# A change to a kernel

A Trainium2 kernel in raw Bass. Each change is traced through the code before it is run; then its result is given, and at the end why.

## The inputs

From the reference program:

~~~python
D_MODEL = 1024
BATCH = 1
SEQ = 256
DEPTH = 2
CHUNK = 64
Q_BLOCK = 128
HEAD_DIM = 64
ROPE_DIM = HEAD_DIM // 4
ROPE_THETA = 500000.0
RMS_EPS = 1e-6
A_HEADS = D_MODEL // (2 * HEAD_DIM)
A_WIDTH = A_HEADS * HEAD_DIM
B_HEADS = D_MODEL // (4 * HEAD_DIM)
B_QK_WIDTH = B_HEADS * 2 * HEAD_DIM
B_VDIM = 2 * HEAD_DIM
B_WIDTH = B_HEADS * B_VDIM
C_WIDTH = D_MODEL // 2
CONV_W = 3
D_HEADS = D_MODEL // (2 * HEAD_DIM)
D_WIDTH = D_HEADS * HEAD_DIM
D_LEFT_CHUNKS = 8
D_BAND = (D_LEFT_CHUNKS + 1) * CHUNK
REL_CLIP = 128
X_HEADS = 4
X_HEAD_DIM = D_MODEL // X_HEADS
N_MEM = 256
D_FF = 2816
N_EVEN = (DEPTH + 1) // 2
N_ODD = DEPTH // 2
EVEN_SIZES = (A_WIDTH, A_WIDTH, A_WIDTH, A_HEADS, B_QK_WIDTH, B_QK_WIDTH, B_WIDTH)
ODD_SIZES = (C_WIDTH, C_WIDTH, C_WIDTH, D_WIDTH, D_WIDTH, D_WIDTH)
EVEN_IN = 3 * A_WIDTH + A_HEADS + 2 * B_QK_WIDTH + B_WIDTH
ODD_IN = 3 * C_WIDTH + 3 * D_WIDTH
EVEN_MIX = A_WIDTH + B_WIDTH
ODD_MIX = C_WIDTH + D_WIDTH
RET_HEADS = 4
def setup_inputs(seed=0):
    out = dict(first_inputs(seed))
    for name, value in second_inputs(seed + 1).items():
        if name != "x":
            out[name + "_2"] = value
    return out
def setup_inputs(seed=0):
    import zlib
    import numpy as np
    out = dict(_drawn_inputs(seed))
    spreads = {}
    factors = {'odd_qk_gains': 8.0,
     'x_qk_gains': 4.244,
     'gla_b_a_2': 17.194,
     'ffn_post_norm_2': 2.785,
     'ffn_pre_norm_2': 3.062,
     'gla_w_a2_2': 2.703,
     'mix_norm_2': 2.764}
    for name, (base, spread) in spreads.items():
        noise = np.random.default_rng([zlib.crc32(name.encode()), seed]).standard_normal(out[name].shape)
        drawn = base * np.exp(spread * noise) if base else spread * noise
        out[name] = jnp.asarray(drawn.astype(out[name].dtype))
    for name, factor in factors.items():
        out[name] = (out[name] * factor).astype(out[name].dtype)
    return out
~~~

## The kernel

This version passes the check below. Parts that the changes do not touch are left out, as marked.

~~~python
from collections import namedtuple
from contextlib import ExitStack
import numpy as np
import concourse.bass as bass
from concourse import mybir
F32 = mybir.dt.float32
F32R = mybir.dt.float32r
I32 = mybir.dt.int32
ALU = mybir.AluOpType
ACT = mybir.ActivationFunctionType
AX = mybir.AxisListType
P = 128
T = 256
D = 1024
KB = D // P
# ... lines 16 to 18 left out
TRI = 3 * P
# ... lines 20 to 27 left out
class Progress:
    def __init__(self):
        self.split = self.evac = self.chain = 0
        self.sums = self.at = None
class Counts:
    def __init__(self):
        self.norm = 0
        self.gen = 0
# ... lines 36 to 41 stand in the diff
        self.conv = 0
Unit = namedtuple("Unit", "raw half k0 nk first last out mode src need slot free held")
PARTIAL = ("xo0a", "xo1a", "mixout0a", "mixout2a", "mixout1a", "mixout3a")
VALUES = ("av", "bv", "dv", "rv", "ev", "gv")
Linear = namedtuple("Linear", "u0 u1 o0 o1")
def gain_columns():
    at, n = {}, 0
# ... lines 49 to 52 left out
        at[name] = n
        n += width
    return at, n
def plan_stream(io):
    loads, units, outs, lin = [], [], [], {}
    slot, holder = 0, [None] * RING
    def add(name, chunks, rows, mode, src, need, frees=lambda c: OTHER, width=CW, row0=0, turn=0):
# ... lines 60 to 80 left out
    def cols(w, c0, n):
# ... lines 82 to 88 left out
    def project(w, *parts):
# ... lines 90 to 137 left out
def build(nc, io, out):
# ... lines 139 to 155 left out
    with ExitStack() as ctx:
        def sb(name, shape, dt=F32):
            return ctx.enter_context(nc.sbuf_tensor(name, shape, dt))
        def sem(name):
            return ctx.enter_context(nc.semaphore(name))
# ... lines 161 to 170 left out
        t1 = sb("t1", [P, KB, T])
        t2 = sb("t2", [P, KB, T])
        keep = sb("keep", [P, 16, T])
        prob = sb("prob", [P, 3, 2, T])
        probT = sb("probT", [P, 2, 2, T])
        gains = sb("gains", [P, NG])
        mats = sb("mats", [P, 7, P])
# ... lines 178 to 181 left out
        rstd = sb("rstd", [P, 2, T])
        wa2 = sb("wa2", [P, 512])
        pos = sb("pos", [P, T], I32)
# ... lines 185 to 191 stand in the diff
        wide = ctx.enter_context(nc.psum_tensor("wide", [P, 4, 512], F32))
        raw_in = [sem(f"raw_in{i}") for i in range(RING)]
        w_hi_ready, w_lo_ready, unit_done = sem("w_hi_ready"), sem("w_lo_ready"), sem("unit_done")
        gate_evac, out_evac = sem("gate_evac"), sem("out_evac")
        hn_hi_ready, hn_lo_ready = sem("hn_hi_ready"), sem("hn_lo_ready")
        mn_hi_ready, mn_lo_ready = sem("mn_hi_ready"), sem("mn_lo_ready")
        silu_done, hid_mul, hid_hi_ready, hid_lo_ready = sem("silu_done"), sem("hid_mul"), sem("hid_hi_ready"), sem("hid_lo_ready")
        squares_added = sem("squares_added")
        squares, sums_done, std_done, normed = sem("squares"), sem("sums_done"), sem("std_done"), sem("normed")
# ... lines 201 to 207 stand in the diff
        masks_in, pos_in, lam_in, wa_in, tables_in = (
            sem("masks_in"), sem("pos_in"), sem("lam_in"), sem("wa_in"), sem("tables_in"))
        gate_step = sem("gate_step")
        gates_spread, gates_masked, gates_plain = sem("gates_spread"), sem("gates_masked"), sem("gates_plain")
        rope_step = sem("rope_step")
        lam_step = sem("lam_step")
        conv_done = sem("conv_done")
        ret_s, ret_p, ret_o, ret_meaned, ret_silu = sem("ret_s"), sem("ret_p"), sem("ret_o"), sem("ret_meaned"), sem("ret_silu")
        ret_squared, ret_gated, ret_sums, ret_std, ret_normed = (
            sem("ret_squared"), sem("ret_gated"), sem("ret_sums"), sem("ret_std"), sem("ret_normed"))
        gla_mm, gla_dve, gla_act = sem("gla_mm"), sem("gla_dve"), sem("gla_act")
        values_meaned, kv_done, states_done, outs_done = (
            sem("values_meaned"), sem("kv_done"), sem("states_done"), sem("outs_done"))
        outs_squared, outs_gated, outs_sums, outs_std, outs_normed = (
            sem("outs_squared"), sem("outs_gated"), sem("outs_sums"), sem("outs_std"), sem("outs_normed"))
        final_out = sem("final_out")
        inverted = sem("inverted")
        keys_sq, keys_added, keys_scaled, keys_sums, keys_std = (
            sem("keys_sq"), sem("keys_added"), sem("keys_scaled"), sem("keys_sums"), sem("keys_std"))
        query_sq, query_sums, query_std = sem("query_sq"), sem("query_sums"), sem("query_std")
        band_in, band_masked = sem("band_in"), sem("band_masked")
# ... lines 229 to 240 left out
        def lower(a):
            return flat(a)[:, 0:TRI]
        triangle, chunked = keep[:, 8, 0:P], lower(keep[:, 10:12, :])
        rope_c, rope_s = keep[:, 12:13, :], keep[:, 13:14, :]
        dil_bias, chunked_odd = lower(work[:, 4:6, :]), lower(work[:, 40:42, :])
        ret_c, ret_sn = work[:, 0:1, :], work[:, 1:2, :]
        dil_c, dil_sn = work[:, 2:3, :], work[:, 3:4, :]
# ... lines 248 to 253 left out
        def gate_bias(h):
            home = work[:, 8:16, :] if h < 4 else keep[:, 4:8, :] if h < 6 else gates_hid
            n = h if h < 4 else h % 2
            return flat(home)[:, TRI * n:TRI * n + TRI]
        def pair_of(a, m):
            return flat(a)[:, 2 * TRI * m:2 * TRI * (m + 1)].rearrange("p (h c) -> p h c", h=2)
        def gate_pair(m):
            return pair_of(work[:, 8:16, :], m) if m < 2 else pair_of(keep[:, 4:8, :] if m < 3 else gates_hid, 0)
        def both(a):
            return a.unsqueeze(1).to_broadcast([P, 2, TRI])
        def slot_pair(m):
            return prob[:, :, :, :].rearrange("p a b t -> p (a b t)")[:, 2 * TRI * (m % 2):2 * TRI * (m % 2 + 1)]\
                .rearrange("p (h c) -> p h c", h=2)
        def slot_turned(n):
            return lower(probT[:, n % 2, :, :])
        def half(a, h):
            return work[64 * (h % 2):64 * (h % 2) + 64, a + h // 2, :]
        def attention(kind):
            q0, k0, bias, v, out0 = {"A": (16, 20, gate_pair, vals(32, 4), 0), "B": (24, 28, lambda m: both(chunked), vals(36, 4), 4),
                                     "D": (16, 20, band_pair, vals(36, 4), 4), "E": (28, 32, lambda m: both(dil_bias), vals(40, 4), 0)}[kind]
            def heads(m):
# ... lines 275 to 278 left out
        def order(s):
            c = Counts()
            def span(*names):
                return [i for name in names for i in range(lin[name].u0, lin[name].u1)]
            def project(*names):
                s.project(span(*names))
            def rms(gain=None):
# ... lines 286 to 290 left out
            def head(src, nb, per, gain, before=(), after=()):
                s.head_norm(c, src, nb, per, gain, before, after)
                c.head += 1
# ... lines 294 to 299 left out
            def att(kind, between, final=False):
                s.attend(c, kind, between, final)
                c.att += 8
                c.pv += 4 if kind == "B" else 8
# ... lines 304 to 312 stand in the diff
            for n in range(2):
                rms("x")
                s.ffn_up(2 * n, n, c, GC[f"ln{n}3"])
# ... lines 316 to 318 left out
                rms("x")
                memk = span(f"memk{n}")
                if n == 0:
                    project("af")
                    s.forget_gates(c)
                    project("aq")
                    s.forget_sums(c)
                    project("ak")
                    s.gate_biases(c)
                    project("av")
                    head(work[:, 16:24, :], 8, 64, ["even"] * 4 + [("even", 1)] * 4, memk[0:2], memk[2:5])
# ... lines 330 to 336 stand in the diff
                    split_cat(4, 8)
                else:
                    project("cb", "cc")
                    s.band_bias(range(0, 2))
                    project("ch")
                    s.band_bias(range(2, 4))
                    s.conv(span("dq", "dk"))
                    c.conv += 1
                    project("dv")
                    memv, half = span("memv1"), span("mixout1a")
                    head(work[:, 16:24, :], 8, 64, ["odd"] * 4 + [("odd", 1)] * 4, memk[0:4], memk[4:8])
# ... lines 348 to 352 left out
                rms("x")
                s.cross_attend(c, n, span(f"xq{n}"), span(f"xo{n}a"))
                c.att, c.pv, c.group, c.fill = c.att + 4, c.pv + 4, c.group + 4, c.fill + 1
                residual(f"xo{n}b", 1.0, f"ln{n}4")
                rms("x")
                s.ffn_up(2 * n + 1, None, c, None)
                residual(f"down{2 * n + 1}", 0.5, f"ln{n + 1}0" if n == 0 else "pre0")
            for n in range(2):
                rms("x")
                s.ffn_up(4 + 2 * n, None, c, None)
                residual(f"down{4 + 2 * n}", 0.5, f"mix{n}")
# ... lines 364 to 373 stand in the diff
                    gr = span("gr")
                    s.gla_gates(span("gk") + gr[0:2])
                    s.gla_scores(gr[2:8])
                    s.gla_heads(c, span("gv"), span("mixout3a"))
                c.fill += 1
                residual(f"mixout{2 + n}", 1.0, f"post{n}")
                rms("x")
                s.ffn_up(5 + 2 * n, None, c, None)
                residual(f"down{5 + 2 * n}", 0.5, "pre1" if n == 0 else None)
            rms()
# ... lines 384 to 389 left out
        def wait_free(eng, o):
            if o >= BANKS:
                kind, n = freed[o - BANKS]
                eng.wait_ge((gate_evac, hid_mul, out_evac)[kind], n)
# ... lines 394 to 403 left out
        wants_column = [any(u.mode == "T" and u.src == "hn" and u.need == g for u in units) for g in range(14)]
        rcol = small[:, 46:48]
        r_vmean, r_gate, r_squares, r_rstd = small[:, 0:8], work[:, 24:28, :], t1[:, 0:4, :], t2[:, 0:4, :]
        g_q, g_k, g_v = work[:, 16:20, :], work[:, 20:24, :], vals(32, 8)
        g_kdec, g_kdecT = t1[:, 0:4, :], t1[:, 4:8, :]
        g_scores = prob[:, 0:2, :, :].rearrange("p s a t -> p (s a t)").rearrange("p (h n q) -> p h n q", h=4, n=4)
        carry = keep[:, 8:12, :]
        g_state = work[:, 4:16, :].rearrange("p (n h) e -> p n h e", n=3)
        g_decay, g_vmean = small[:, 0:16], small[:, 16:24]
        g_gate, g_squares, g_rstd = work[:, 24:32, :], t1[:, 0:4, :], t2[:, 4:8, :]
        nmax = small[:, 16:22].rearrange("p (s q) -> p s q", s=3)
# ... lines 415 to 420 stand in the diff
        query_rstd = small[:, 50:58].rearrange("p (h q) -> p h q", h=4)
        x_gain = small[:, 58:62]
# ... lines 423 to 428 left out
        def _(sp):
            sp.dma_start(gains[:, :], io["gains"]).then_inc(const_in, 16)
            sp.dma_start(x[:, :, :], io["x"].rearrange("(k p) t -> p k t", p=P)).then_inc(x_in, 16)
            for r, (src, nk, width) in enumerate(loads):
                if r == 1:
                    sp.dma_start(mats[:, :, :], io["mats"]).then_inc(mats_in, 16)
                    sp.dma_start(colc[:, :], io["cols"]).then_inc(mats_in, 16)
                if r >= RING:
                    sp.wait_ge(w_lo_ready, last_of_load[r - RING] + 1)
                sp.dma_start(raw[:, r % RING, 0:nk, 0:width], src).then_inc(raw_in[r % RING], 16)
            for k in range(0, KB, 2):
                sp.wait_ge(normed, KB * MEM_NORMS + k + 2)
                sp.dma_start(out.rearrange("(k p) t -> p k t", p=P)[:, k:k + 2, :], t1[:, k:k + 2, :]).then_inc(final_out, 16)
            sp.wait_ge(final_out, 16 * KB // 2)
        @block.tensor
        def _(pe):
            s = Stages()
            state = Progress()
            def lead_pair(i):
                pair = [(n, units[n], w_hi[:, units[n].slot], w_lo[:, units[n].slot], out_ap(units[n].out)) for n in (i, i + 1)]
# ... lines 449 to 463 left out
            def unit(i):
# ... lines 465 to 492 left out
                else:
# ... lines 494 to 496 left out
                    pair, t = u.slot - u.half, u.half
# ... lines 498 to 509 left out
            def take(ids):
                for i in ids:
                    if isinstance(i, tuple):
                        continue
                    unit(i)
                    if units[i].last:
                        state.evac = freed[units[i].out][1]
# ... lines 517 to 531 left out
            def rms(i, column):
# ... lines 533 to 537 left out
            def ffn_up(f, n, c, gain):
                l = lin[f"up{f}"]
                for j, i in enumerate(range(l.u0, l.u1)):
                    unit(i)
                    if n is not None and j == 11:
                        pe.wait_ge(squares_added, 7 * (c.norm + 1))
                        nc.tensor.matmul(wide[:, 1, 0:T], ones, t1[:, 0, :], start=True, stop=True).then_inc(sums_done, 1)
            def head_norm(c, src, nb, per, gain, before, after):
                take(before)
                pe.wait_ge(gates_masked, 8)
                pe.wait_ge(head_sq, c.head + 1)
                m = ones64 if per == 64 else ones
                for b in range(nb // 2):
                    mm = nc.tensor.matmul(wide[:, b, :], m, t1[:, 2 * b:2 * b + 2, :].rearrange("p b t -> p (b t)"),
# ... lines 552 to 569 stand in the diff
                def score(m):
                    if kind in "BE" and m < 2:
                        pe.wait_ge(rot_added, c.rot - 2 + 2 * m)
                    if m:
                        pe.wait_ge(biased, c.att + 2 * m)
                    for j, (q, k) in enumerate(heads(m)):
                        nc.tensor.matmul(wide[:, j, 0:P], q[:, 0:P], k[:, 0:P], start=True, stop=True)
                    for j, (q, k) in enumerate(heads(m)):
                        nc.tensor.matmul(wide[:, j, P:TRI], q[:, P:T], k, start=True, stop=True).then_inc(scores, 1)
                def turn(m, j, n):
                    pe.wait_ge(probs, c.att + 2 * m + 2)
                    if c.pv + n:
                        pe.wait_ge(turned_copied, c.pv + n)
# ... lines 583 to 586 left out
                def weigh(m):
                    vs = values(m)
                    n, size = len(vs) * m, P // len(vs)
                    pe.wait_ge(turned_copied, c.pv + n + len(vs))
                    if c.group + m:
                        pe.wait_ge(att_out, c.group + m)
# ... lines 593 to 595 left out
                    for j, v in enumerate(vs):
                        nc.tensor.matmul(o[j][:, P:T], v[:, 1, :], slot_turned(n + j)[:, T:TRI], start=False, stop=True)\
                            .then_inc(attended, 1)
                pe.wait_ge(head_std, c.head)
                pe.wait_ge(head_normed, c.head)
# ... lines 601 to 614 left out
            def cross_attend(c, n, xq, xo):
# ... lines 616 to 621 left out
                def score(h):
                    pe.wait_ge(out_evac, freed[units[xq[2 * h + 1]].out][1])
                    if h == 0:
                        pe.wait_ge(keys_scaled, n + 1)
                    if h >= 2:
                        pe.wait_ge(biased, c.att + h - 1)
# ... lines 628 to 635 left out
                    if h >= 2:
                        pe.wait_ge(att_out, c.group + h - 1)
# ... lines 638 to 642 left out
                def turn(h):
                    pe.wait_ge(probs, c.att + h + 1)
                    pe.wait_ge(turned_copied, c.pv + h)
# ... lines 646 to 733 left out
            def gla_gates(between):
                pe.wait_ge(wa_in, 16)
                pe.wait_ge(out_evac, freed[lin["gq"].o0][1])
# ... lines 737 to 740 left out
            def gla_scores(between):
# ... lines 742 to 754 left out
            def gla_heads(c, gv, mo):
                def products(h):
                    pe.wait_ge(out_evac, freed[units[gv[2 * h + 1]].out][1])
# ... lines 758 to 760 left out
                    for n in range(3):
                        p0 = 64 * (n % 2)
# ... lines 763 to 803 left out
                sums(3)
                take(mo[4:8])
            s.setup, s.rms, s.residual, s.ffn_up, s.project, s.write_out = setup, rms, residual, ffn_up, take, write_out
# ... lines 807 to 813 stand in the diff
        @block.scalar
        def _(act):
            s = Stages()
            state = Progress()
            def link(ins):
                state.chain += 1
                ins.then_inc(act_chain, 1)
                act.wait_ge(act_chain, state.chain)
            def split_after(i):
                while state.split < len(units) and (units[state.split].free or 0) <= i + 1:
                    n, u = state.split, units[state.split]
# ... lines 825 to 830 left out
            def take(ids):
                for i in ids:
                    if isinstance(i, tuple):
                        cat_split(state.at, range(*i))
                        continue
                    if units[i].last:
                        state.evac = freed[units[i].out][1]
                    if name_of[i] == "rv":
                        ret_value_means(i)
                    split_after(i)
# ... lines 841 to 859 left out
            def square(k):
                nc.scalar.activation(t1[:, k, :], x[:, k, :], ACT.Square).then_inc(squares, 1)
            def first_fill(gain):
# ... lines 863 to 871 left out
                nc.scalar.activation(rope_s, hidf[:, 0:1, :], ACT.Sin).then_inc(rope_step, 1)
                nc.scalar.activation(hidf[:, 1:2, :], hidf[:, 0:1, :], ACT.Sin, scale=0.5).then_inc(rope_step, 1)
            def rms(i, column):
# ... lines 875 to 879 left out
            def residual(c, name, scale, gain):
# ... lines 881 to 884 left out
                for n in range(l.u0, l.u1):
# ... lines 886 to 888 left out
                    if u.last:
                        act.wait_ge(out_evac, freed[u.out][1])
# ... lines 891 to 920 left out
            def cat_split(c, blocks):
# ... lines 922 to 932 left out
            def head_norm(c, src, nb, per, gain, before, after):
# ... lines 934 to 948 left out
            def attend(c, kind, between, final):
# ... lines 950 to 981 left out
            def cross_attend(c, n, xq, xo):
# ... lines 983 to 1002 left out
                def copy_turned(h):
                    act.wait_ge(turned, c.pv + h + 1)
                    if h >= 2:
                        act.wait_ge(attended, c.pv + h - 1)
                    nc.scalar.activation(probT[:, h % 2, :, :], wide[:, 2, :].rearrange("p (k q) -> p k q", k=2),
                                         ACT.Copy).then_inc(turned_copied, 1)
                def high_out(h):
                    act.wait_ge(att_out, c.group + h + 1)
# ... lines 1011 to 1054 left out
            def ret_gate(c):
                act.wait_ge(out_evac, state.evac)
                nc.scalar.activation(r_gate, r_gate, ACT.Silu).then_inc(ret_silu, 1)
                logs()
            def retention(c, half):
# ... lines 1060 to 1080 left out
                stats(2)
                high_out(2)
                take(half[4:6])
# ... lines 1084 to 1090 stand in the diff
                b = t2[:, 0:4, :]
                logs()
                act.wait_ge(gla_dve, 1)
# ... lines 1094 to 1098 left out
                nc.scalar.activation(t1[:, 4:8, :], b, ACT.Exp, scale=1.0 / 16.0).then_inc(gla_act, 1)
                nc.scalar.activation(work[:, 4:8, :], b, ACT.Exp, scale=-1.0 / 16.0).then_inc(gla_act, 1)
                take(between[2:4])
                act.wait_ge(gla_dve, 3)
                nc.scalar.activation(work[:, 0:4, :], work[:, 0:4, :], ACT.Exp, scale=1.0 / 16.0).then_inc(gla_act, 1)
# ... lines 1104 to 1106 left out
            def gla_scores(between):
# ... lines 1108 to 1112 left out
                act.wait_ge(out_evac, state.evac)
# ... lines 1114 to 1149 left out
                stats(3)
                high_out(3)
                take(mo[4:8])
# ... lines 1153 to 1159 stand in the diff
            s.gate_biases = gate_biases
            order(s)
        @block.vector
        def _(dve):
            s = Stages()
            state = Progress()
            def link(ins):
                state.chain += 1
                ins.then_inc(dve_chain, 1)
                dve.wait_ge(dve_chain, state.chain)
# ... lines 1170 to 1178 left out
            def take(ids):
                for i in ids:
                    if isinstance(i, tuple):
                        cat_split(state.at, range(*i))
                        continue
                    u, name = units[i], name_of[i]
                    dve.wait_ge(unit_done, i + 1)
                    ps = out_ap(u.out)
                    if name == "af":
                        ins = nc.vector.tensor_tensor(forget_z(0), ps[0:8], rstd[0:8, 0, :], ALU.mult)
                    elif name == "ga":
                        ins = nc.vector.tensor_tensor(t2[96:128, 6, :], ps[96:128], rstd[96:128, 0, :], ALU.mult)
                    elif name in PARTIAL:
                        k = u.out - lin[name].o0
                        ins = nc.vector.tensor_tensor(x[:, k, :], x[:, k, :], ps, ALU.add)
                    elif u.src == "mn":
                        ins = nc.vector.tensor_copy(dest_ap(i), ps)
                    elif u.mode == "F":
                        ins = nc.vector.tensor_tensor(dest_ap(i), ps, rstd[:, 0, :], ALU.mult)
                    elif name == "rv":
                        n = 2 * (i - lin[name].u0)
                        dve.wait_ge(ret_meaned, n + 2)
                        for e in range(2):
                            ins = nc.vector.tensor_scalar(dest_ap(i)[:, P * e:P * e + P], ps[:, P * e:P * e + P],
                                                          r_vmean[:, n + e:n + e + 1], rcol[:, u.half:u.half + 1],
                                                          ALU.subtract, ALU.mult)
                    elif name == "gv":
                        n = i - lin[name].u0
                        dve.wait_ge(values_meaned, n + 1)
                        ins = nc.vector.tensor_scalar(dest_ap(i), ps, g_vmean[:, n:n + 1], rcol[:, u.half:u.half + 1],
                                                      ALU.subtract, ALU.mult)
                    else:
                        ins = nc.vector.tensor_scalar(dest_ap(i), ps, rcol[:, u.half:u.half + 1], None, ALU.mult)
                    ins.then_inc(out_evac, 1)
                    state.evac = freed[u.out][1]
                    split_after(i)
# ... lines 1215 to 1256 left out
            def rms(i, column):
# ... lines 1258 to 1262 left out
            def cat_split(c, blocks):
# ... lines 1264 to 1267 left out
            def residual(c, name, scale, gain):
                l, later = lin[name], []
                if name in ("xo0b", "xo1b", "mixout0", "mixout2", "mixout1", "mixout3"):
                    dve.wait_ge(out_evac, freed[l.o0 - 1][1])
                for n in range(l.u0, l.u1):
                    u = units[n]
                    if u.last:
                        k = u.out - l.o0
                        dve.wait_ge(unit_done, n + 1)
                        if u.src == "hid":
                            link(nc.vector.scalar_tensor_tensor(hidf[:, k % 2, :], out_ap(u.out), scale, rstd[:, 0, :],
                                                                ALU.mult, ALU.mult))
                            nc.vector.tensor_tensor(x[:, k, :], x[:, k, :], hidf[:, k % 2, :], ALU.add).then_inc(out_evac, 1)
                        else:
                            nc.vector.tensor_tensor(x[:, k, :], x[:, k, :], out_ap(u.out), ALU.add).then_inc(out_evac, 1)
# ... lines 1283 to 1290 left out
                dve.wait_ge(out_evac, freed[l.o1 - 1][1])
            def ffn_up(f, n, c, gain):
# ... lines 1293 to 1310 left out
                for ch in range(FF // CW):
# ... lines 1312 to 1319 left out
                    if n is not None and ch == 3:
# ... lines 1321 to 1325 left out
                        for k in range(9):
                            if k < 8:
                                nc.vector.scalar_tensor_tensor(t1[:, k, :], keep[:, k, :], gains[:, gain + k:gain + k + 1],
# ... lines 1329 to 1331 left out
            def head_norm(c, src, nb, per, gain, before, after):
                take(before)
                dve.wait_ge(head_std, c.head + 1)
                if not before:
                    dve.wait_ge(head_sq, c.head + 1)
                for b in range(nb):
                    ins = nc.vector.scalar_tensor_tensor(src[:, b, :], src[:, b, :], gain_col(gain[b]), t2[:, b, :],
# ... lines 1339 to 1357 stand in the diff
                per = 1 if kind == "B" else 2
                state.at = c
                def bias(m):
                    dve.wait_ge(scores, c.att + 2 * m + 2)
                    if m >= 2:
                        dve.wait_ge(turned, c.pv + per * (m - 1))
                    p = slot_pair(m)
                    link(nc.vector.scalar_tensor_tensor(p, wide[:, 0:2, 0:TRI], 0.125, bias_of(m), ALU.mult, ALU.add))
                    nc.vector.tensor_reduce(pair_nmax[:, m % 2, :, 0], p[:, :, 0:P], AX.X, ALU.max, negate=True).then_inc(biased, 1)
                    nc.vector.tensor_reduce(pair_nmax[:, m % 2, :, 1], p[:, :, P:TRI], AX.X, ALU.max, negate=True).then_inc(biased, 1)
                def normalise(m):
                    dve.wait_ge(expd, c.att + 2 * m + 2)
                    p, r = slot_pair(m), pair_rinv[:, m % 2]
                    link(nc.vector.reciprocal(r, pair_rsum[:, m % 2]))
                    if kind != "B":
                        for qt, cols in enumerate((slice(0, P), slice(P, TRI))):
                            nc.vector.tensor_tensor(p[:, :, cols], p[:, :, cols],
                                                    r[:, :, qt:qt + 1].to_broadcast([P, 2, P + P * qt]), ALU.mult).then_inc(probs, 1)
                    else:
                        nc.vector.tensor_scalar(rinv_lam, r[:, 1, :], neg_lam, None, ALU.mult)
                        nc.vector.tensor_scalar(p[:, 0, 0:P], p[:, 0, 0:P], r[:, 0, 0:1], None, ALU.mult)
                        nc.vector.tensor_scalar(p[:, 0, P:TRI], p[:, 0, P:TRI], r[:, 0, 1:2], None, ALU.mult).then_inc(probs, 1)
                        dve.wait_ge(probs, c.att + 2 * m + 1)
# ... lines 1381 to 1383 left out
                def copy_out(m):
                    dve.wait_ge(attended, c.pv + per * (m + 1))
                    nc.vector.tensor_copy(cat[:, out0 + m, :], wide[:, 3, 0:T]).then_inc(att_out, 1)
# ... lines 1387 to 1414 left out
            def cross_attend(c, n, xq, xo):
                def bias(h):
# ... lines 1417 to 1421 left out
                    if h == 3:
                        dve.wait_ge(turned, c.pv + 1)
                    if h >= 2:
                        dve.wait_ge(probs, g - 1)
                    for qt in range(2):
                        ins = nc.vector.scalar_tensor_tensor(prob[:, g % 3, qt, :], wide[:, h % 2, T * qt:T * qt + T],
                                                             query_rstd[:, h, qt:qt + 1], key_rstd[:, h, :], ALU.mult, ALU.mult)
                    link(ins)
                    nc.vector.tensor_reduce(nmax[:, g % 3, :], prob[:, g % 3, :, :], AX.X, ALU.max, negate=True)\
                        .then_inc(biased, 1)
# ... lines 1432 to 1535 left out
            def gla_gates(between):
# ... lines 1537 to 1554 left out
            def gla_scores(between):
                dve.wait_ge(out_evac, state.evac)
# ... lines 1557 to 1561 left out
                nc.vector.tensor_tensor(g_k, g_k, work[:, 4:8, :], ALU.mult).then_inc(gla_dve, 1)
# ... lines 1563 to 1565 left out
                for r in range(2):
                    rows = slice(64 * r, 64 * r + 64)
                    ins = nc.vector.tensor_tensor(g_scores[rows, :, r::2, :].rearrange("p h c q -> p (h c) q"),
# ... lines 1569 to 1572 left out
            def gla_heads(c, gv, mo):
# ... lines 1574 to 1585 left out
                def scaled(h):
                    dve.wait_ge(outs_std, h + 1)
                    dve.wait_ge(outs_gated, h + 1)
                    nc.vector.tensor_tensor(cat[:, 2 * h:2 * h + 2, :], cat[:, 2 * h:2 * h + 2, :],
                                            g_rstd[:, h:h + 1, :].to_broadcast([P, 2, T]), ALU.mult).then_inc(outs_normed, 1)
# ... lines 1591 to 1603 left out
                cat_split(c, [4, 5])
                take(mo[0:2])
                gated(3)
                take(mo[2:4])
                scaled(3)
                cat_split(c, [6, 7])
# ... lines 1610 to 1615 stand in the diff
            s.cross_keys, s.cross_attend = cross_keys, cross_attend
            order(s)
        @block.gpsimd
        def _(pool):
            s = Stages()
            def add_squares(i):
                for k in range(1, 8):
# ... lines 1623 to 1625 left out
                    nc.gpsimd.tensor_tensor(t1[:, 0, :], t1[:, 0, :], t1[:, k, :], ALU.add).then_inc(squares_added, 1)
            def setup():
                pool.dma_start(prob[:, 0, 0, :], io["lam"].partition_broadcast(P)).then_inc(lam_in, 16)
# ... lines 1629 to 1643 left out
            def residual(c, name, scale, gain):
                add_squares(c.norm)
                if name == "down2":
                    pool.wait_ge(unit_done, lin[name].u1)
                    pool.dma_start(work[:, 40:42, :], io["masks"][:, 2:4, :]).then_inc(band_in, 16)
                    pool.dma_start(work[:, 8:14, :], io["band"][:, 0:6, :]).then_inc(band_in, 16)
                    pool.dma_start(keep[:, 8:14, :], io["band"][:, 6:12, :]).then_inc(band_in, 16)
                if name == "down4":
                    pool.wait_ge(unit_done, lin[name].u1)
                    pool.dma_start(work[:, 0:4, :], io["rotations"]).then_inc(tables_in, 16)
                    pool.dma_start(work[:, 4:6, :], io["masks"][:, 4:6, :]).then_inc(tables_in, 16)
                    pool.dma_start(keep[:, 8:16, :], io["decay"]).then_inc(tables_in, 16)
            def gla_gates(between):
                nc.gpsimd.memset(carry, 1.0).then_inc(pool_chain, 1)
                pool.wait_ge(pool_chain, 2)
                nc.gpsimd.memset(carry.rearrange("p h t -> p (h t)").rearrange("p (c j) -> p c j", j=64)[:, :, 0:1], 0.0)\
                    .then_inc(pool_chain, 1)
# ... lines 1661 to 1667 stand in the diff
TWO_PI = 2.0 * float(np.pi)
TWO_PI_PARTS = (6.28125, 1014 * 2.0 ** -19, TWO_PI - 6.28125 - 1014 * 2.0 ** -19)
ROUND = 1.5 * 2.0 ** 23
def constants():
    f32 = np.float32
    p = np.arange(P)
    mats = np.zeros((P, 7, P), f32)
    mats[:, 0] = np.eye(P)
# ... lines 1676 to 1685 stand in the diff
    cols = np.zeros((P, 4), f32)
# ... lines 1687 to 1693 stand in the diff
    count = ((q >= k) & (q - k <= 128)) * 1.0 + ((q >= k) & ((q - k) % 4 == 0)) + ((q >= k) & ((q - k) % 16 == 0))
    kinds = [np.where(q >= k, f32(0), off), np.where(q // 64 >= k // 64, f32(0), off),
             np.where(count > 0, np.log(np.maximum(count, 1.0)), off)]
    masks = np.zeros((P, 6, T), f32)
    for i, m in enumerate(kinds):
        masks[:, 2 * i:2 * i + 2].reshape(P, 2 * T)[:, 0:TRI] = np.concatenate([m[0:P, 0:P], m[P:T, 0:P], m[P:T, P:T]], axis=1)
# ... lines 1700 to 1708 left out
    rot = np.stack([np.cos(ret), np.sin(ret), np.cos(dil), np.sin(dil)], axis=1).astype(f32)
# ... lines 1710 to 1755 left out
~~~

## The check

Each version is built for the chip and then run in the instruction-level simulator with its race detector on. The run must end, and the outputs must be finite and agree with the reference within bounds. A version can fail by a data race, a semaphore race, a deadlock, NaN or inf, wrong values, a read of memory that it has not written, or a refusal by the build. The simulator fills memory that was never written with NaN and refuses most reads of bytes that still belong to an earlier tile. The race detector takes semaphore waits and drains, with what follows from them, as order. Queue order serves between TensorE's matmuls and transposes, except in the row-tile case below; on another engine it does not order a compute instruction's write after an earlier compute instruction's read, whatever the distance. It also counts as data races, when nothing orders them, two engines on one PSUM bank and 32-partition quadrant, reads included; two matmuls from different row tiles of one tiling mode into one bank and quadrant; and two Pool instructions in which different Q7 cores both read or both write the same 16 partitions, the cores being counted from each operand's start partition. A wait on an engine's compute instruction covers its earlier compute instructions. Most reads of SBUF or PSUM bytes last written under another tensor's name are refused, padding included.

## Change 1, to the kernel above

~~~diff
--- before.py
+++ after.py
@@ -36,6 +36,7 @@
         self.fill = 0
         self.head = 0
         self.rot = 0
+        self.rope = 0
         self.att = 0
         self.pv = 0
         self.group = 0
@@ -185,7 +186,7 @@
         with nc.sbuf_tensor("hid_hi", [P, HB, T], F32R) as hid_hi, nc.sbuf_tensor("hid_lo", [P, HB, T], F32R) as hid_lo:
             pass
         work = sb("work", [P, 2 * HB, T])
-        ident, ones, ones64, perm_rope, perm_ret = (mats[:, i, :] for i in range(5))
+        ident, ones, ones64, perm_ret = (mats[:, i, :] for i in (0, 1, 2, 4))
         key_before = mats[:, 5, 0:64]
         eps_col, rope_freq = colc[:, 0:1], colc[:, 1:2]
         acc = ctx.enter_context(nc.psum_tensor("acc", [P, BANKS, 512], F32))
@@ -201,7 +202,7 @@
         const_in, mats_in, mem_in, x_in = sem("const_in"), sem("mats_in"), sem("mem_in"), sem("x_in")
         dve_chain, act_chain, pool_chain = sem("dve_chain"), sem("act_chain"), sem("pool_chain")
         head_sq, head_sums, head_std, head_normed = sem("head_sq"), sem("head_sums"), sem("head_std"), sem("head_normed")
-        rot_done, rot_added = sem("rot_done"), sem("rot_added")
+        rot_done, rot_added, rot_in = sem("rot_done"), sem("rot_added"), sem("rot_in")
         scores, biased, expd, probs, turned, turned_copied = (
             sem("scores"), sem("biased"), sem("expd"), sem("probs"), sem("turned"), sem("turned_copied"))
         attended, att_out = sem("attended"), sem("att_out")
@@ -304,9 +305,13 @@
                 c.group += 4
             def split_cat(a, b):
                 s.cat_split(c, range(a, b))
-            def rotate(src, perm, cs, sn, between=()):
-                s.rotate(c, src, perm, cs, sn, between)
+            def rotate(src, cs, sn, between=()):
+                s.rotate(c, src, cs, sn, between)
                 c.rot += 4
+            def rope(src, cs, sn, between=()):
+                s.rope(c, src, cs, sn, between)
+                c.rot += 4
+                c.rope += 1
             s.setup()
             s.first_fill(GC["ln00"])
             c.gen += 1
@@ -330,7 +335,7 @@
                     att("A", deal(memk[5:8] + span("bq", "bk"), 1, 1, 1, 1, 1, 0, 1, 1, 0, 1, 1, 0, 1, 1, 0))
                     bv, memv, half = span("bv"), span("memv0"), span("mixout0a")
                     head(work[:, 24:32, :], 8, 64, [("even", 2)] * 4 + [("even", 3)] * 4, bv[0:2], bv[2:4] + memv[0:2])
-                    rotate(work[:, 24:32, :], perm_rope, rope_c, rope_s, memv[2:4])
+                    rope(work[:, 24:32, :], rope_c, rope_s, memv[2:4])
                     att("B", [[memv[4:6], memv[6:8], [(0, 4)]], [half[0:1], half[1:2], []], [half[2:3], [], []],
                               [half[3:4], [], []], [half[4:5], [], []]])
                     head(cat[:, 4:8, :], 4, 128, ["subln"] * 4, half[5:6], half[6:8])
@@ -364,10 +369,10 @@
                 rms("x")
                 if n == 0:
                     project("eq", "ek")
-                    rotate(work[:, 28:36, :], perm_rope, dil_c, dil_sn, span("ev"))
+                    rope(work[:, 28:36, :], dil_c, dil_sn, span("ev"))
                     att("E", deal(span("rq", "rk", "rg"), 1, 1, 1, 1, 1, 0, 1, 1, 0, 1, 1, 0, 1, 1, 1), final=True)
                     s.ret_gate(c)
-                    rotate(work[:, 16:24, :], perm_ret, ret_c, ret_sn, span("rv"))
+                    rotate(work[:, 16:24, :], ret_c, ret_sn, span("rv"))
                     s.retention(c, span("mixout2a"))
                 else:
                     project("ga", "gq")
@@ -415,6 +420,7 @@
         rsum = small[:, 22:28].rearrange("p (s q) -> p s q", s=3)
         rinv = small[:, 28:34].rearrange("p (s q) -> p s q", s=3)
         rinv_lam = small[:, 34:36]
+        rope_q, rope_k = prob[:, 0:2, :, :].rearrange("p a b t -> p (a b) t"), probT[:, :, :, :].rearrange("p a b t -> p (a b) t")
         pair_nmax, pair_rsum, pair_rinv = (small[:, n:n + 8].rearrange("p (s h q) -> p s h q", s=2, h=2) for n in (0, 8, 16))
         key_sq = [work[:, 24:32, :], work[:, 8:16, :]]
         key_sum, key_rstd = work[:, 32:36, :], work[:, 36:40, :]
@@ -552,18 +558,16 @@
                                           start=True, stop=True)
                 mm.then_inc(head_sums, 1)
                 take(after)
-            def rotate(c, src, perm, cs, sn, between):
-                if c.rot == 0:
-                    pe.wait_ge(head_normed, c.head)
-                else:
-                    pe.wait_ge(out_evac, state.evac)
-                    pe.wait_ge(biased, c.att)
-                    pe.wait_ge(turned_copied, c.pv)
-                    pe.wait_ge(att_out, c.group)
+            def rope(c, src, cs, sn, between):
+                take(between)
+            def rotate(c, src, cs, sn, between):
+                pe.wait_ge(out_evac, state.evac)
+                pe.wait_ge(biased, c.att)
+                pe.wait_ge(turned_copied, c.pv)
+                pe.wait_ge(att_out, c.group)
                 for n, b in enumerate((0, 2, 1, 3)):
-                    pe_rot = nc.tensor.matmul(wide[:, n, :], perm, src[:, 2 * b:2 * b + 2, :].rearrange("p b t -> p (b t)"),
-                                              start=True, stop=True)
-                    pe_rot.then_inc(rot_done, 1)
+                    nc.tensor.matmul(wide[:, n, :], perm_ret, src[:, 2 * b:2 * b + 2, :].rearrange("p b t -> p (b t)"),
+                                     start=True, stop=True).then_inc(rot_done, 1)
                 take(between)
             def attend(c, kind, between, final):
                 heads, _, values, _ = attention(kind)
@@ -807,7 +811,7 @@
             s.conv, s.band_bias = take, lambda pairs: None
             s.first_fill = s.cat_split = s.forget_gates = s.forget_sums = s.cross_keys = lambda *a: None
             s.cross_attend, s.gate_biases = cross_attend, gate_biases
-            s.head_norm, s.rotate, s.attend = head_norm, rotate, attend
+            s.head_norm, s.rotate, s.rope, s.attend = head_norm, rotate, rope, attend
             s.retention, s.ret_gate = retention, lambda c: None
             s.gla_gates, s.gla_scores, s.gla_heads = gla_gates, gla_scores, gla_heads
             order(s)
@@ -1084,7 +1088,18 @@
                 stats(3)
                 high_out(3)
                 take(half[6:8])
-            def rotate(c, src, perm, cs, sn, between):
+            def rope(c, src, cs, sn, between):
+                act.wait_ge(attended, c.pv)
+                if c.rope:
+                    act.wait_ge(out_evac, state.evac)
+                else:
+                    act.wait_ge(head_normed, c.head)
+                for b, home in ((0, rope_q), (4, rope_k)):
+                    for p0 in (0, 64):
+                        for to, at in ((p0, p0 + 8), (p0 + 8, p0)):
+                            act.dma_start(home[to:to + 8], src[at:at + 8, b:b + 4, :]).then_inc(rot_in, 16)
+                take(between)
+            def rotate(c, src, cs, sn, between):
                 take(between)
             def gla_gates(between):
                 z, e, l = t1[:, 0:4, :], t1[:, 4:8, :], t1[:, 4:8, :]
@@ -1153,7 +1168,7 @@
             s.setup, s.rms, s.residual, s.ffn_up, s.project, s.first_fill = setup, rms, residual, ffn_up, take, first_fill
             s.cat_split, s.head_norm, s.attend, s.forget_gates = cat_split, head_norm, attend, forget_gates
             s.cross_keys, s.cross_attend = cross_keys, cross_attend
-            s.ret_gate, s.gla_gates, s.gla_scores, s.rotate = ret_gate, gla_gates, gla_scores, rotate
+            s.ret_gate, s.gla_gates, s.gla_scores, s.rotate, s.rope = ret_gate, gla_gates, gla_scores, rotate, rope
             s.retention, s.conv = retention, take
             s.gla_heads = gla_heads
             s.band_bias = s.write_out = s.forget_sums = lambda *a: None
@@ -1339,19 +1354,25 @@
                                                          ALU.mult, ALU.mult)
                 ins.then_inc(head_normed, 1)
                 take(after)
-            def rotate(c, src, perm, cs, sn, between):
-                if c.rot == 0:
-                    dve.wait_ge(head_normed, c.head)
-                else:
+            def spin(pair, turned_pair, shifted, cs, sn):
+                nc.vector.tensor_tensor(turned_pair, shifted, sn.to_broadcast([P, 2, T]), ALU.mult)
+                link(nc.vector.tensor_tensor(pair, pair, cs.to_broadcast([P, 2, T]), ALU.mult))
+                nc.vector.tensor_tensor(pair, pair, turned_pair, ALU.add).then_inc(rot_added, 1)
+            def rope(c, src, cs, sn, between):
+                if c.rope:
                     dve.wait_ge(tables_in, 16 * 3)
                     dve.wait_ge(out_evac, state.evac)
+                dve.wait_ge(rot_in, 128 * (c.rope + 1))
+                for b in (0, 2, 1, 3):
+                    home = (rope_q if b < 2 else rope_k)[:, 2 * (b % 2):2 * (b % 2) + 2, :]
+                    spin(src[:, 2 * b:2 * b + 2, :], t1[:, 2 * b:2 * b + 2, :], home, cs, sn)
+                take(between)
+            def rotate(c, src, cs, sn, between):
+                dve.wait_ge(tables_in, 16 * 3)
+                dve.wait_ge(out_evac, state.evac)
                 for n, b in enumerate((0, 2, 1, 3)):
-                    pair, turned_pair = src[:, 2 * b:2 * b + 2, :], t1[:, 2 * b:2 * b + 2, :]
-                    dve.wait_ge(rot_done, c.rot + n + 1)
-                    nc.vector.tensor_tensor(turned_pair, wide[:, n, :].rearrange("p (a t) -> p a t", a=2),
-                                            sn.to_broadcast([P, 2, T]), ALU.mult)
-                    link(nc.vector.tensor_tensor(pair, pair, cs.to_broadcast([P, 2, T]), ALU.mult))
-                    nc.vector.tensor_tensor(pair, pair, turned_pair, ALU.add).then_inc(rot_added, 1)
+                    dve.wait_ge(rot_done, n + 1)
+                    spin(src[:, 2 * b:2 * b + 2, :], t1[:, 2 * b:2 * b + 2, :], wide[:, n, :].rearrange("p (a t) -> p a t", a=2), cs, sn)
                 take(between)
             def attend(c, kind, between, final):
                 _, bias_of, _, out0 = attention(kind)
@@ -1610,6 +1631,7 @@
                 take(mo[4:8])
             s.setup, s.rms, s.residual, s.ffn_up, s.project, s.first_fill = setup, rms, residual, ffn_up, take, first_fill
             s.cat_split, s.head_norm, s.attend, s.forget_gates, s.write_out = cat_split, head_norm, attend, forget_gates, write_out
+            s.rope = rope
             s.rotate, s.conv, s.retention, s.ret_gate = rotate, conv, retention, lambda c: None
             s.gla_gates, s.gla_scores, s.gla_heads = gla_gates, gla_scores, gla_heads
             s.band_bias, s.forget_sums, s.gate_biases = band_bias, forget_sums, gate_biases
@@ -1661,7 +1683,7 @@
                 nc.gpsimd.memset(g_scores, 0.0).then_inc(pool_chain, 1)
             s.setup, s.first_fill, s.ffn_up, s.residual, s.gla_gates = setup, first_fill, ffn_up, residual, gla_gates
             s.cross_keys = s.cross_attend = s.forget_sums = s.gate_biases = lambda *a: None
-            s.rms = s.project = s.head_norm = s.attend = s.ret_gate = s.cat_split = s.rotate = lambda *a: None
+            s.rms = s.project = s.head_norm = s.attend = s.ret_gate = s.cat_split = s.rotate = s.rope = lambda *a: None
             s.forget_gates = s.band_bias = s.conv = s.retention = s.gla_scores = s.gla_heads = s.write_out = lambda *a: None
             order(s)
 PI = float(np.float32(np.pi))
@@ -1676,10 +1698,6 @@
     mats[:, 1] = 1.0
     mats[:, 2] = (p[:, None] // 64) == (p[None, :] // 64)
     for m in range(P):
-        if m % 64 < 8:
-            mats[m + 8, 3, m] = -1.0
-        elif m % 64 < 16:
-            mats[m - 8, 3, m] = 1.0
         mats[(m + 64) % P, 4, m] = -1.0 if m < 64 else 1.0
     mats[:, 5, 0:64] = (p[:, None] % 64) <= np.arange(64)[None, :]
     rope = f32(500000.0) ** (-np.arange(0, 16, 2, dtype=f32) / f32(16))
@@ -1687,7 +1705,7 @@
     cols[:, 0] = EPS
     for m in range(P):
         if m % 64 < 16:
-            cols[m, 1] = rope[m % 8]
+            cols[m, 1] = rope[m % 8] if m % 16 >= 8 else -rope[m % 8]
     t = np.arange(T)
     q, k = t[:, None], t[None, :]
     off = f32(-1e30)
~~~

### Trace

1. Hunks in order.
 - `Counts` gains `rope`.
 - `perm_rope` leaves the unpacking; `perm_ret` stays at mats index 4.
 - New semaphore `rot_in`.
 - `order` splits `rotate` (retention only) from `rope` (B in layer 0, then E). Both add 4 to `c.rot`; `rope` adds 1 to `c.rope`.
 - `rope_q` views `prob[:, 0:2]` as [128, 4, 256]; `rope_k` views `probT` as [128, 4, 256].
 - PE: `rope` is only `take(between)`; `rotate` loses its first-call branch.
 - ACT: `rope` issues 8 DMAs from `src` into the two homes.
 - DVE: `spin` is shared; `rope` reads the homes, `rotate` reads `wide`.
 - Pool and registration lines.
 - Constants: mats 3 is no longer filled; the sign moves into `cols[m, 1]`.

2. The shift. For p0 = 0 the pairs (to, at) are (0, 8) and (8, 0); for p0 = 64 they are (64, 72) and (72, 64). So home rows 0-7 take src rows 8-15, and rows 8-15 take rows 0-7. The old matrix gave -src[m+8] for m%64 < 8 and +src[m-8] for 8 to 15. The new frequency is `-rope[m % 8]` for m%16 < 8, so the sine carries the minus sign. `rope_s` is a Sin of the angle, and the visible cosine input is a Sin of half the angle; a cosine is even. The sign agrees for B. For E the tables come from `np.sin(dil)`, and the definition of `dil` is among left-out lines; whether the sign reaches it cannot be read here.

3. DMA count and legality. Two homes, two p0, two pairs: 8 DMAs of 16 make 128, and `dve.wait_ge(rot_in, 128 * (c.rope + 1))` waits for 128, then 256. The Trainium skill warns about intermediate values of a semaphore shared by in-flight DMAs; here the wait is for the full sum of all DMAs issued so far, so it closes. Issue from ACT is HWDGE, with no cast, since `work`, `prob` and `probT` are all F32 by default. Partitions sit in dim 0 on both sides.

4. Are the DMA sources ready? First call: `act.wait_ge(head_normed, c.head)`, and DVE increments it after the last block of the head. Second call: `act.wait_ge(out_evac, state.evac)`, where ACT's `take` over "eq", "ek" has set `state.evac`. Closed.

5. Are the DMA destinations free? `act.wait_ge(attended, c.pv)` with c.pv = 8 after A. The final `attended` comes from PE after every turn that reads `prob` and every weigh that reads `probT`. DVE's writes of `prob` precede the turns through `probs`; ACT's copies into `probT` precede the weighs through `turned_copied`. Closed.

6. After the rope, does B overwrite a home too early? DVE's `bias` rewrites `prob`. The spin that reads the home is followed by `link(...)`, and that wait covers earlier DVE instructions. ACT's writes of `probT` follow `turned`, itself behind `probs` and so behind DVE. Closed.

7. In-place update of `src` and `t1`. DVE writes `pair` only after `rot_in`, when the DMAs have read everything. `t1` held the head squares; `head_norm` on DVE waits for `head_std`, which stands behind PE's sums. Inside `spin`, the product in `turned_pair` precedes the linked instruction, so the add sees both. Closed.

8. Removed PE waits. The score waits on `rot_added` at `c.rot - 2 + 2 * m`: 2 and 4 for B, 6 and 8 for E. The order b = 0, 2, 1, 3 makes q pair 0 and k pair 0 ready at 2. `wide` was read by ACT for the head sums: `pe.wait_ge(head_std, c.head)` in `attend` remains. DVE's earlier `wide` reads lie before its `rot_added`. For bank 2 and the output bank, the `turned_copied` and `att_out` waits remain. `rotate` waits on `rot_done` n + 1, correct with one caller left. Closed.

9. Who writes the bytes the spin reads? The read is `home = (rope_q if b < 2 else rope_k)[:, 2 * (b % 2):2 * (b % 2) + 2, :]`, all 128 partitions and 2 × 256 columns. The DMAs fill only partitions 0-15 and 64-79. The other 96 partitions keep what was there, multiplied by a sine of 0, so they must be written and finite.

10. `rope_q`, b = 0 and 1: flat columns 0 to 1023 of `prob`. `slot_pair(m)` covers 768 columns at 0 or 768, full width, in A's `bias` for m = 0 and 1. Probabilities then lie there, so they are finite and 0 × value is 0. Closed.

11. `rope_k`, b = 2: blocks 0 and 1 are `probT[:, 0, 0, :]` and `probT[:, 0, 1, :]`, flat columns 0 to 511 of slot 0. A uses `slot_turned(n)` = `lower(probT[:, n % 2, :, :])`, and `lower` is `flat(a)[:, 0:TRI]` with TRI = 384. Weighing reads up to `T:TRI`, so columns 384 to 511 are not part of A's triangle. Those are block 1, columns 128 to 255. For b = 3, slot 1 has the same gap in block 3.

12. Does anything else write them before? The printed full write of `probT` is `copy_turned` in `cross_attend`, `probT[:, h % 2, :, :]`. In `order`, layer 0 runs A, head B, rope, B, and only later `s.cross_attend(c, n, ...)`. So it is too late for the first rope and early enough for E. The lam DMA goes to `prob[:, 0, 0, :]`; `memset(g_scores, 0.0)` is on `prob` and in the last layer. The body of A's copy of the turned blocks and parts of setup are left out, but `slot_turned` is the printed view and nothing printed or added fills the tail.

13. Consequence: on the third spin of the first rope, DVE's `tensor_tensor(turned_pair, shifted, sn...)` reads partitions 16-63 and 80-127 of those 128 columns, never written. They hold NaN; NaN times 0 is NaN, and the add would put it into B's keys for the second 128 positions. The old path read `wide`, fully written by matmuls, and had no such need. This follows on any schedule.

14. Weighing. Orders and counts hold. The sign of the dilated tables is open but comes later. The fault met first is the read of unwritten `probT` columns 384-511 in the first rope. The forecast is a failure on that read, which could also be reported as the NaN it carries; a left-out earlier write of the whole `probT` is the only escape.

Verdict before the run: it reads memory that it has not written, or goes out of bounds (chance of passing: 12 in 100).

### Result

The version read memory that it had not written, or went out of bounds.

~~~text
RuntimeError: Attempt to read data for sbuf tensor probT (id: 20) accessed memory that's partially uninitialized
~~~

## Trying a fix

Steps 9 to 13 found it. The message's `probT`, "partially uninitialized", is the third spin of the first rope reading `rope_k`: per slot, columns 384 to 511, outside `TRI` = 384, have no writer on partitions 16-63 and 80-127. A repair can write those columns before the DMAs; a DVE memset in the first `head_norm` does.

~~~diff
--- before.py
+++ after.py
@@ -1347,4 +1347,6 @@
             def head_norm(c, src, nb, per, gain, before, after):
                 take(before)
+                if c.head == 0:
+                    nc.vector.memset(probT[:, :, 1, P:T], 0.0)
                 dve.wait_ge(head_std, c.head + 1)
                 if not before:
~~~

The memset covers the tail of both slots, and A's triangles leave it alone. ACT's `head_normed` wait covers this earlier DVE instruction, so the DMAs follow it, and the spin follows them through `rot_in`. No count changes. The left-out cross-attention and setup lines could still hide a race, and the definition of `dil` could still lack the minus sign; both seem less likely than a pass. Chance of passing: 83 in 100.

The patched version passed the check.

The run confirms the fill: no left-out line races with the memset, and the signs of `dil` agree within the bounds. It was not run on a chip. The patch cures the fault, since the bytes are written before the DMAs, and its only cost is one added DVE instruction. The cause's "the third spin of the first rope" is false: in the order 0, 2, 1, 3, b = 2 comes second, and b = 3 meets the gap of slot 1.

## Why change 1 failed

The rule is the check's: a DVE `tensor_tensor` may not read memory never written, and a factor of zero does not excuse the read. Before the change `wide` was protected, because each matmul wrote its whole 512-column output.

On a chip, leftover finite bytes times a zero sine would be harmless, while NaN or inf bytes would spoil B's keys, so harm is unclear; not run.

The trace in hindsight. The forecast was right. Step 11 decided it by setting the 384-column triangle against the 512 columns read, with steps 9 and 12 supplying the unwritten partitions and the late `cross_attend` write. Step 13 is false in "on the third spin of the first rope": the order 0, 2, 1, 3 makes b = 2 the second spin. Steps 2, 11, 12 and 14 had left-out lines in play; the message confirms that no hidden line wrote the whole tail. Step 2's open doubt about the sign for E is settled in the simulator, since the patched version leaves the constants alone. The DMA count in step 3 also stays at 8 × 16 = 128 there.

To carry over. When a matmul that writes its whole output is replaced by a partial copy into a reused buffer, check that every partition and column the consumer reads was written earlier, even where a zero factor would cancel it; compare the earlier user's packed width (here 384) with the new read's (512).
